# A change to a kernel

A Trainium2 kernel in raw Bass. Each change is traced through the code before it is run; then its result is given, and at the end why.

## The inputs

From the reference program:

~~~python
D_MODEL = 1024
BATCH = 1
SEQ = 512
DEPTH = 2
EPS = 1e-6
DA_HEADS = 8
DA_QK_DIM = 64
DA_V_DIM = 2 * DA_QK_DIM
DA_WIDTH = DA_HEADS * DA_V_DIM
Q_BLOCK = 128
ML_HEADS = 4
ML_QK_DIM = 128
ML_V_DIM = 256
ML_WIDTH = ML_HEADS * ML_V_DIM
ML_CHUNK = 128
CONV_WIDTH = 4
SG_GROUPS = 8
SG_CHUNK = 128
SG_WIDTH = 2 * D_MODEL
SG_GROUP_DIM = SG_WIDTH // SG_GROUPS
EVEN_SIZES = (
    DA_HEADS * 2 * DA_QK_DIM,
    DA_HEADS * 2 * DA_QK_DIM,
    DA_WIDTH,
    DA_WIDTH,
    2 * ML_HEADS * ML_QK_DIM,
    ML_WIDTH,
    ML_HEADS,
    ML_HEADS,
    ML_WIDTH,
    ML_WIDTH,
)
EVEN_IN = sum(EVEN_SIZES)
ODD_SIZES = (SG_WIDTH, SG_WIDTH, SG_WIDTH)
ODD_IN = sum(ODD_SIZES)
DEPTH_2 = 1
N_META = 16
CONV_WIDTH_2 = 3
D_CONV = D_MODEL
CONV_GROUPS = 16
SB_HEAD_DIM = 64
SB_HEADS = 16
D_ATTN = SB_HEADS * SB_HEAD_DIM
N_BRANCH = 2
D_IN = 3 * D_CONV + 3 * D_ATTN + N_BRANCH * D_MODEL
D_FF = 2816
RMS_EPS = 1e-6
_drawn_inputs = setup_inputs
def setup_inputs(seed=0):
    out = dict(first_inputs(seed))
    for name, value in second_inputs(seed + 1).items():
        if name != "x":
            out[name + "_2"] = value
    return out
def setup_inputs(seed=0):
    import zlib
    import numpy as np
    out = dict(_drawn_inputs(seed))
    spreads = {}
    factors = {'l0_b_igate': 64.0,
     'l0_conv_b': 3.16,
     'l0_lambda_q2': 5.565,
     'l0_lambda_k2': 27.493,
     'b_gate_2': 8.0,
     'l0_lambda_q1': 64.0,
     'l0_lambda_k1': 64.0}
    for name, (base, spread) in spreads.items():
        noise = np.random.default_rng([zlib.crc32(name.encode()), seed]).standard_normal(out[name].shape)
        drawn = base * np.exp(spread * noise) if base else spread * noise
        out[name] = __import__('jax').numpy.asarray(drawn.astype(out[name].dtype))
    for name, factor in factors.items():
        out[name] = (out[name] * factor).astype(out[name].dtype)
    return out
~~~

## The kernel

This version passes the check below. Parts that the changes do not touch are left out, as marked.

~~~python
import math
from contextlib import ExitStack
import concourse.bass as bass
from concourse import mybir
ALU = mybir.AluOpType
ACT = mybir.ActivationFunctionType
F32 = mybir.dt.float32
F32R = mybir.dt.float32r
BF16 = mybir.dt.bfloat16
AX_X = mybir.AxisListType.X
P = 128
EPS = 1e-6
# ... lines 13 to 41 left out
):
    _, T, D = x.shape
    KD = D // P
    NT = T // P
    NM = meta_tokens_2.shape[0]
    TF = NM + T
    MA = 4
    A0 = NM - MA
# ... lines 50 to 58 left out
    SG = l1_w_spatial.shape[0]
# ... lines 60 to 90 left out
        for name, src in rows:
# ... lines 92 to 95 left out
    with ExitStack() as ctx:
        def sem(name):
            return ctx.enter_context(nc.semaphore(name))
        def sems(stage, names):
            return {n: sem(f"{stage}_{n}") for n in names.split()}
# ... lines 101 to 116 left out
        ident = sb(const, "ident", [P, P])
        ones = sb(const, "ones", [P, P])
# ... lines 119 to 165 left out
        acc = sb(w_, "acc", [P, TF])
        sq = sb(w_, "sq", [P, 2, TF])
        dg_hi = sb(w_, "dg_hi", [P, NT, P], F32R)
        dg_lo = sb(w_, "dg_lo", [P, NT, P], F32R)
        rbs = sb(w_, "rbs", [P, TF])
        xn = sb(w_, "xn", [P, 2, TF])
# ... lines 172 to 234 left out
        wsp = sb(b_, "wsp", [P, SG, P])
        brow = sb(b_, "brow", [1, SG, P])
        w_ = again(W, NORM_BYTES)
        wspT = sb(w_, "wspT", [P, SG, P])
        bsp = sb(w_, "bsp", [P, SG, P])
# ... lines 240 to 293 left out
        zz = bank("zz", 2)
        tt = bank("tt")
        oo = bank("oo")
        aux = bank("aux")
        rb = bank("rb")
        banks = [pj[:, 0, :], pj[:, 1, :], zz[:, 0, :], zz[:, 1, :], tt[:, 0, :], oo[:, 0, :], aux[:, 0, :], rb[:, 0, :]]
        x_in = [sem(f"x_in{t}") for t in range(NT)]
        raw_in = [sem(f"raw_in{s}") for s in range(NSLOT)]
        hi_done = sem("hi_done")
        lo_done = sem("lo_done")
        tile_done = sem("tile_done")
# ... lines 305 to 311 stand in the diff
        ML = sems("mlstm", "conv_in conv silu_t qk v vturned vtok kturned ktok rows spread dmask enm products weights "
                           "update state den num tanh_o h square sums mean power diag spread_r tanh_z zs y yhi "
                           "ylo")
        SV = sems("spatial", "loaded masked turned half gelu sums mean power")
        SU = sems("gating", "gelu tanh z scaled mixed y yhi ylo")
        MX = sems("mix", "half q k v b c x g conv vturned vtok z log w a turned probsT pv o ychi yclo pc "
                         "meta_step ahi alo pa mhi mlo meta")
        GATE_STEP = {name: i + 1 for i, name in enumerate("f log rows weights turned columns".split())}
        LAM_STEP = {name: i + 1 for i, name in enumerate("dots products exp lam".split())}
        META_STEP = {name: i + 1 for i, name in enumerate(
            "even scores logs weights probs turned probsT values out".split())}
        FF = sems("ffn", "half u conv gelu y yhi ylo sum turned copied")
# ... lines 324 to 327 left out
        MZ = MO + D
        MIX_COLS = (3 * D, 4 * D, 5 * D, 0, D, 2 * D, 6 * D, 7 * D)
        HALF = [slice(0, TA // 2), slice(TA // 2, TA)]
# ... lines 331 to 340 stand in the diff
        def column(name, k=0):
            r, at = col[name]
            return cols[r][:, bass.ds(at + k, 1)]
        block = ctx.enter_context(nc.Block())
        @block.sync
        def _(sp):
            for t in range(NT):
                sp.dma_start(xt[:, t, :], x[0, t * P:(t + 1) * P, :]).then_inc(x_in[t], 16)
            def fetch(n, it, per, src):
                slot, _ = weight_slot(n, it, per)
                sp.wait_ge(lo_done, n + per * it + 1)
                sp.dma_start(raw[:, slot], src).then_inc(raw_in[slot], 16)
            fetch(G_0, 0, 0, weight_tile(l0_w_in, MG))
            with sp.Fori(0, HD) as i:
                for b, c in enumerate(DIFF_COLS):
# ... lines 356 to 391 left out
            for k in range(KD):
                sp.wait_ge(FF["copied"], k + 1)
# ... lines 394 to 397 left out
        def _(pool):
# ... lines 399 to 411 left out
            pool.affine_select(out=mask_meta[:], in_=mask_meta[:], compare_op=ALU.is_ge, fill=MASKED, base=A0 - 1,
                               pattern=[[-1, NM]], channel_multiplier=1).then_inc(S["consts"], 1)
            for r in (1, 2):
                for name, src in ROWS[r]:
                    a = col[name][1]
                    pool.dma_start(vrow[a:a + src.shape[0], r, :], src).then_inc(S["rows_in"], 16)
            pool.dma_start(mt[:, :], meta_tokens_2).then_inc(S["meta_in"], 16)
            def power(mean, done, n, meta=0):
                pool.wait_ge(mean, n)
# ... lines 421 to 426 stand in the diff
                power(DA["mean"], DA["power"], i + 1)
# ... lines 428 to 433 stand in the diff
            pool.dma_start(brow[:], l1_b_spatial.rearrange("(a g) t -> a g t", a=1)).then_inc(SV["loaded"], 16)
# ... lines 435 to 443 stand in the diff
            link = Chain(act, act_chain)
            def split(n, it=0, per=0):
                slot, turn = weight_slot(n, it, per)
# ... lines 447 to 449 left out
            def finished(n, it=0, per=0):
                act.wait_ge(tile_done, n + per * it + NSLOT + 1)
            def squares(q, c0, c1, ready):
# ... lines 453 to 462 stand in the diff
                if meta:
                    act.activation(rbs[:, NM - meta:NM], aux[:, 0, 16:16 + meta], ACT.Copy, scale=scale)
                act.activation(rbs[:, NM:TF], rb[:, 0, :], ACT.Copy, scale=scale).then_inc(N["copied"], 1)
            def round_x(r, c0, c1):
                for k in range(KD):
                    act.wait_ge(N["scaled"], KD * r + k + 1)
                    act.activation(x_hi[:, k, c0:c1], xn[:, k % 2, c0:c1], ACT.Copy).then_inc(N["rounded"], 1)
            for name, src in ROWS[0]:
                a = col[name][1]
                act.dma_start(vrow[a:a + src.shape[0], 0, :], src).then_inc(S["first_in"], 16)
            for j, v in enumerate((l0_lambda_q1, l0_lambda_k1, l0_lambda_q2, l0_lambda_k2)):
                act.dma_start(lamv[:, j, :], v.rearrange("(a d) -> a d", a=1)).then_inc(S["first_in"], 16)
            for j, v in enumerate((l0_b_igate, l0_b_fgate)):
                act.dma_start(bif[:, j:j + 1], v.rearrange("(d a) -> d a", a=1)).then_inc(S["first_in"], 16)
# ... lines 477 to 483 stand in the diff
            split(G_0 + AHEAD)
            finished(G_0)
            act.activation(gate[:], pj[0:2 * HM, 0, :], ACT.Copy).then_inc(G["copied"], 1)
            act.wait_ge(G["copied"], 1)
# ... lines 488 to 510 left out
            def head(hd, par, proj=True, prev=True, prev2=True):
                for b in range(4):
# ... lines 513 to 518 left out
                    if b == 2 and prev2:
                        act.wait_ge(DA["pv"], (hd - 1) * NT)
                        act.activation(osq[:], oo[:, 0, :], ACT.Square).then_inc(DA["square"], 1)
# ... lines 522 to 556 left out
            def ml_head(hd, tail=True):
# ... lines 558 to 581 left out
                act.wait_ge(ML["spread"], hd * 3 + 3)
# ... lines 583 to 587 left out
                act.activation(m_enm[:], oo[:, 0, :], ACT.Exp, scale=-1.0).then_inc(ML["enm"], 1)
# ... lines 589 to 608 left out
            def project(tile0, q, rounds):
                with act.Fori(0, rounds) as i:
                    for f in range(2):
                        for b in range(2):
                            split(tile0 + 2 * f + b + AHEAD, i, 4)
                        finished(tile0 + 2 * f + 1, i, 4)
                        act.wait_ge(N["added"], i * 2 + (added(q) + f))
                        act.activation(sq[:, f, NM:TF], pj[:, f, :], ACT.Square).then_inc(N["squared"], 1)
# ... lines 617 to 625 stand in the diff
                for b in range(2):
                    if b == 0:
                        act.wait_ge(SV["half"], i * 2 + (c // 2 + 1))
                    else:
                        finished(V_0 + c + 1, i, 4)
                    act.activation(gv[:, bass.ds(i * 4 + c, 2), 2 * b:2 * b + 2, :].rearrange("p f t n -> p t f n"),
                                   pj[:, b, :].rearrange("p (t f n) -> p t f n", t=2, f=2),
                                   ACT.Gelu_apprx_tanh).then_inc(SV["gelu"], 1)
# ... lines 634 to 649 left out
            uz(0, 0, 0, prev=False)
            uz(1, 0, 2)
            with act.Fori(1, KD) as i:
                uz(i * 2, i, 0)
# ... lines 654 to 660 stand in the diff
            def logs(pr, e):
                n = NM + (e % NT + 1) * P
                z = zz[:].rearrange("p b n -> p (b n)")[:, 512 - NM:512 - NM + n]
# ... lines 664 to 669 left out
            def weights(pr, e):
                n, j = NM + (e % NT + 1) * P, pr * 8 + e
                act.wait_ge(MX["w"], j + 1)
                need(act, MX["turned"], j)
# ... lines 674 to 754 left out
            for f in range(KD):
                split(W_0 + f + AHEAD)
                for hf in range(2):
# ... lines 758 to 763 left out
                    if f >= 2 and hf == 0:
                        act.wait_ge(N["added"], added(5) + f)
                    ins = act.activation(sq[:, f % 2, sl], pj[:, hf, 0:HN], ACT.Square)
                    ins.then_inc(N["squared"] if hf else MX["meta"], 1)
# ... lines 768 to 808 left out
            for j, m in enumerate(DOWN_ORDER):
                act.wait_ge(FF["sum"], j + 1)
                if j >= 2:
                    act.wait_ge(N["added"], added(7) + j)
                act.activation(sq[:, j % 2, NM:TF], banks[m], ACT.Square).then_inc(N["squared"], 1)
            spread(7)
            for k in range(KD):
                act.wait_ge(FF["turned"], k + 1)
                act.activation(ob[:, :, k * P:(k + 1) * P], pj[:, k % 2, :].rearrange("p (t n) -> p t n", t=NT),
                               ACT.Copy).then_inc(FF["copied"], 1)
        @block.tensor
        def _(pe):
# ... lines 821 to 838 left out
            for t in range(NT):
                pe.wait_ge(x_in[t], 16)
                for k in range(KD):
                    ins = pe.transpose(banks[k][:, t * P:(t + 1) * P], xt[:, t, k * P:(k + 1) * P], ident[:])
                    if t == NT - 1:
                        ins.then_inc(S["turned"], 1)
            pe.wait_ge(S["copied"], 1)
            pe.wait_ge(S["meta_in"], 16)
            for k in range(KD):
                ins = pe.transpose(pj[:, 0, k * NM:(k + 1) * NM], mt[:, k * P:(k + 1) * P], ident[0:NM, 0:NM])
            ins.then_inc(S["turned"], 1)
            pe.wait_ge(S["first_in"], 16 * N_FIRST_LOADS)
            pe.wait_ge(S["rows_in"], 16 * N_ROW_LOADS)
            pe.wait_ge(S["copied"], KD)
            for r, n in enumerate(nrows):
                ins = pe.transpose(pj[:, 1, r * P:r * P + n], vrow[0:n, r, :], ident[0:n, 0:n])
            ins.then_inc(S["turned"], 1)
            def norm_sums(q, meta=0):
                pe.wait_ge(N["added"], added(q) + KD + 1)
                for t in range(NT):
                    ins = pe.matmul(aux[:, 0, t:t + 1], acc[:, NM + t * P:NM + (t + 1) * P], ones[:, 0:1],
                                    start=(t == 0), stop=(t == NT - 1 and not meta), skip_group_check=True)
                if meta:
# ... lines 862 to 879 stand in the diff
                pe.wait_ge(diag, 2 * n)
                pe.matmul(rb[:, 0, :], ones_r[:], lo[:], start=False, stop=True).then_inc(done, 1)
            def norm_spread(q, meta=0):
                if meta:
                    pe.wait_ge(N["diag"], 2 * q + 1)
                    pe.matmul(aux[:, 0, 16:16 + meta], ones[0:meta, :], dgm[0:meta, 0:meta], start=True, stop=True)
                spread_rows(dg_hi, dg_lo, N["diag"], q + 1, N["spread"])
            norm_sums(0)
            norm_spread(0)
            pe.wait_ge(S["lam_step"], LAM_STEP["dots"])
            pe.matmul(aux[:, 0, 8:10], ones[0:1, :], lamd[:], start=True, stop=True).then_inc(S["lam_step"], 1)
            def abreast(ready, products):
                pe.wait_ge(lo_done, products[-1][0] + NSLOT + 1)
                for k in range(KD):
                    ready(k)
                    for n, dst, hi, lo, tok, done in products:
# ... lines 896 to 901 left out
            pe.wait_ge(S["copied"], KD + 2)
# ... lines 903 to 915 left out
            def scores(hd, qt, par):
# ... lines 917 to 922 left out
                for c in range(2):
                    r = slice(c * QD, (c + 1) * QD)
                    ins = pe.matmul(zz[:, c, 0:n], qT[r, par, qt * P:n], kT[r, par, 0:n], start=False, stop=True,
                                    skip_group_check=True)
                ins.then_inc(DA["scores"], 1)
            def turn_probs(hd, qt):
# ... lines 929 to 933 left out
                ins.then_inc(DA["turned"], 1)
# ... lines 935 to 945 left out
            def head(hd, par, proj=True, prev=True, prev2=True):
                for b in range(4):
# ... lines 948 to 960 left out
                    if proj and (b or prev):
                        if b == 0:
                            need(pe, DA["v"], hd)
                        elif b == 1:
                            if prev:
                                pe.wait_ge(DA["zs"], hd)
                            else:
                                pe.wait_ge(G["copied"], 1)
# ... lines 969 to 976 left out
                    if b == 2 and prev2:
                        pe.wait_ge(DA["square"], hd - 1)
                        pe.wait_ge(G["step"], GATE_STEP["columns"])
# ... lines 980 to 1005 left out
            def ml_head(hd, tail=True):
# ... lines 1007 to 1027 left out
                pe.matmul(tt[:, 0, :], m_sel[:], r_iw[:], start=True, stop=True).then_inc(ML["spread"], 1)
                pe.matmul(oo[:, 0, :], m_sel[:], r_mt[:], start=True, stop=True).then_inc(ML["spread"], 1)
                pe.matmul(zz[:, 0, :], m_sel[:], r_nm[:], start=True, stop=True)
                for c in range(NT):
                    ins = pe.matmul(zz[:, 0, c * P:(c + 1) * P], ident_b[:], mask_ge[:], start=False, stop=(c == NT - 1),
                                    skip_group_check=True)
                ins.then_inc(ML["spread"], 1)
# ... lines 1035 to 1081 left out
            def project(tile0, q, banks_free, hi, lo, ready, middle=None):
                def run(i, first):
                    for f in range(2):
                        for b in range(2):
# ... lines 1086 to 1088 left out
                            elif b == 0:
                                pe.wait_ge(N["taken"], i * 2 + (KD * (q // 2) + f - 1))
# ... lines 1091 to 1095 left out
                with pe.Fori(1, KD // 2) as i:
                    run(i, False)
            project(O_0, 1, lambda f: pe.wait_ge(ML["zs"], 2 * HM), y_hi, y_lo,
                    lambda k: pe.wait_ge(DA["ylo"], HD) if k < KD else pe.wait_ge(ML["ylo"], k - KD + 1),
# ... lines 1100 to 1114 stand in the diff
                pe.wait_ge(N["squared"], 3 * KD)
                for k in range(KD):
                    pe.wait_ge(N["split"], KD + k + 1)
                    for t in range(NT):
                        dst = pj[:, t // 2, (t % 2) * 2 * P:(t % 2 + 1) * 2 * P]
                        tok = slice(NM + t * P, NM + (t + 1) * P)
                        pe.matmul(dst, x_hi[:, k, tok], w_hi[:, slot:slot + 2, k, :], start=(k == 0 and t % 2 == 0),
                                  stop=False, skip_group_check=True)
                        pe.matmul(dst, x_lo[:, k, tok], w_hi[:, slot:slot + 2, k, :], start=False, stop=False,
                                  skip_group_check=True)
                        ins = pe.matmul(dst, x_hi[:, k, tok], w_lo[:, slot:slot + 2, k, :], start=False,
                                        stop=(k == KD - 1), skip_group_check=True)
                        if t == 1 and k == KD - 1:
                            ins.then_inc(SV["half"], 1)
                ins.then_inc(tile_done, 2)
            def v_unit(c, i):
# ... lines 1131 to 1133 left out
                for t in range(NT):
                    dst = pj[:, t // 2, (t % 2) * 2 * P:(t % 2 + 1) * 2 * P]
                    tok = slice(NM + t * P, NM + (t + 1) * P)
                    if t % 2 == 0:
                        pe.wait_ge(SV["gelu"], i * 4 + (c - 1 + t // 2))
                    for k in range(KD):
                        pe.matmul(dst, x_hi[:, k, tok], w_hi[:, slot:slot + 2, k, :], start=(k == 0), stop=False)
                        pe.matmul(dst, x_lo[:, k, tok], w_hi[:, slot:slot + 2, k, :], start=False, stop=False)
                        ins = pe.matmul(dst, x_hi[:, k, tok], w_lo[:, slot:slot + 2, k, :], start=False,
                                        stop=(k == KD - 1))
                    if t == 1:
                        ins.then_inc(SV["half"], 1)
                ins.then_inc(tile_done, 2)
            v_first()
            v_unit(2, 0)
# ... lines 1149 to 1154 stand in the diff
                else:
                    pe.wait_ge(SU["gelu"], f)
                product(U_0 + c, i, 4, pj[:, (U_0 + c) % 2, :], xh, xl)
                if not first:
                    pe.wait_ge(SU["z"], f)
                product(U_0 + c + 1, i, 4, pj[:, (U_0 + c + 1) % 2, :], xh, xl)
                pe.wait_ge(SU["scaled"], f + 1)
                for t in range(NT):
                    ins = pe.matmul(zz[:, c // 2, t * P:(t + 1) * P], gvs[:, c // 2, t, :], wspT[:, bass.ds(i, 1), :],
# ... lines 1164 to 1168 left out
                uz(i * 2, i, 0)
                uz(i * 2 + 1, i, 2)
            project(R_0, 3, lambda f: pe.wait_ge(SU["z" if f == (U_0 + 1) % 2 else "gelu"], 2 * KD), s_hi, s_lo,
# ... lines 1172 to 1178 stand in the diff
                    for hf in range(2):
                        free(hf)
                    toks = [slice(at + hf * width, at + (hf + 1) * width) for hf in range(2)]
# ... lines 1182 to 1186 left out
                for hf in range(2):
# ... lines 1188 to 1191 left out
                    dst = pj[:, hf, 0:width]
                    for k in range(KD):
                        pe.matmul(dst, w_hi[:, slot, k, :], hi[:, k, tok], start=(k == 0), stop=False)
# ... lines 1195 to 1197 left out
            def item_scores(pr, e, par):
# ... lines 1199 to 1206 left out
                pe.matmul(zz[:, 1, 0:(qt + 1) * P], s_q[r, par, q0:q0 + P], s_k[r, par, NM:NM + (qt + 1) * P],
                          start=False, stop=True, skip_group_check=True).then_inc(MX["z"], 1)
            def turn_item(pr, e):
# ... lines 1210 to 1215 left out
                ins.then_inc(MX["turned"], 1)
            def item_values(pr, e, par):
                j, c, qt = pr * 8 + e, e // NT, e % NT
                r = slice(c * QD, (c + 1) * QD)
                dst = oo[r, 0, qt * P:(qt + 1) * P]
# ... lines 1221 to 1226 left out
                pe.matmul(dst, s_vmp[:, par, r], s_aTm[:], start=False, stop=True).then_inc(MX["pv"], 1)
# ... lines 1228 to 1319 left out
            for f in range(KD):
                def free(hf):
                    if f == 0:
                        pe.wait_ge(MX["pa"], 3 * KD - 2 + hf)
                    elif hf == 0:
                        pe.wait_ge(MX["meta"], f)
                    else:
                        pe.wait_ge(N["squared"], 5 * KD + f)
                halves(W_0 + f, 0, 0, MX["half"], m_hi, m_lo, 0, HN, free,
# ... lines 1329 to 1335 stand in the diff
                    pe.wait_ge(FF["u"], f * 2 + (hf - 1))
                if first and c == 0:
                    abreast(lambda k: pe.wait_ge(N["split"], 3 * KD + k + 1),
                            [(F_0, pj[:, 0, 0:HN], x_hi, x_lo, slice(A0, A0 + HN), FF["half"]),
                             (F_0, pj[:, 1, 0:HN], x_hi, x_lo, slice(A0 + HN, TF), tile_done),
                             (F_0 + 1, zz[:, 0, :], x_hi, x_lo, real, tile_done)])
                    return
                halves(F_0 + c, i, 4, FF["half"], x_hi, x_lo, A0, HN, free)
                if not first:
                    pe.wait_ge(FF["y"], f - 1)
                product(F_0 + c + 1, i, 4, zz[:, c // 2, :], xh, xl)
# ... lines 1347 to 1374 left out
            for k in range(KD):
                pe.wait_ge(N["residual"], 3 * KD + k + 1)
                if k >= 2:
                    pe.wait_ge(FF["copied"], k - 1)
                for t in range(NT):
                    ins = pe.transpose(pj[:, k % 2, t * P:(t + 1) * P], h[:, k, NM + t * P:NM + (t + 1) * P], ident[:])
                ins.then_inc(FF["turned"], 1)
        @block.vector
        def _(dve):
            link = Chain(dve, dve_chain)
            dve.sem_inc(lo_done, NSLOT)
            link(dve.memset(ones[:], 1.0))
            dve.tensor_copy(ones_r[:], ones[:])
            dve.memset(half[:], -0.5).then_inc(S["ones"], 1)
# ... lines 1389 to 1393 left out
            def add_squares(q, k, c0, c1):
                dve.wait_ge(N["squared"], k + KD * q + 1)
                dve.wait_ge(N["added"], k + (added(q) + 1))
# ... lines 1397 to 1406 stand in the diff
                dve.wait_ge(N["power"], q + 1)
                if meta:
                    dve.tensor_scalar(dgm[0:meta, 0:meta], ident[0:meta, 0:meta], rstd[0:meta, NT:NT + 1], None,
                                      ALU.mult)
                diagonals(dg_hi, dg_lo, N["diag"])
            def diagonals(hi, lo, done):
                link(dve.tensor_copy(rs_hi[:], rstd[:, 0:NT]))
                link(dve.tensor_tensor(rs_lo[:], rstd[:, 0:NT], rs_hi[:].bitcast(F32), ALU.subtract))
                for dst, r in ((hi, rs_hi), (lo, rs_lo)):
# ... lines 1416 to 1427 stand in the diff
                rest_x(r, KD - 1, c0, c1)
            def rest_x(r, k, c0, c1):
                dve.wait_ge(N["rounded"], KD * r + k + 1)
# ... lines 1431 to 1439 stand in the diff
            dve.memset(acc[:], 0.0).then_inc(N["added"], 1)
            for k in range(KD):
                dve.wait_ge(S["turned"], k + 1)
                dve.tensor_copy(h[:, k, NM:TF], banks[k]).then_inc(S["copied"], 1)
# ... lines 1444 to 1446 left out
            dve.wait_ge(S["turned"], KD + 1)
            dve.tensor_copy(h[:, :, 0:NM], pj[:, 0, 0:KD * NM].rearrange("p (k t) -> p k t", k=KD)).then_inc(S["copied"], 1)
            dve.wait_ge(S["turned"], KD + 2)
            for r, n in enumerate(nrows):
                ins = dve.tensor_copy(cols[r][:], pj[:, 1, r * P:r * P + n])
            ins.then_inc(S["copied"], 1)
            for j in range(2):
                link(dve.tensor_tensor(lamp[:, j, :], lamv[:, 2 * j, :], lamv[:, 2 * j + 1, :], ALU.mult))
            dve.tensor_reduce(lamd[:], lamp[:], AX_X, ALU.add).then_inc(S["lam_step"], 1)
# ... lines 1456 to 1458 left out
            dve.wait_ge(S["copied"], KD + 2)
# ... lines 1460 to 1470 left out
            def gate_steps(b):
                if b == 0:
                    dve.wait_ge(G["copied"], 1)
                    dve.tensor_scalar(gi[:], gate[0:HM, :], bif[:, 0:1], None, ALU.add)
                    dve.wait_ge(G["moved_f"], 16)
                    dve.tensor_scalar(gf[:], gf[:], bif[:, 1:2], None, ALU.add).then_inc(G["step"], 1)
                if b == 2:
# ... lines 1478 to 1490 left out
                    dve.tensor_tensor(g_mt[:], gb[:], gm[:], ALU.add).then_inc(G["step"], 1)
            def gate_columns():
# ... lines 1493 to 1501 left out
                dve.wait_ge(G["step"], GATE_STEP["turned"])
# ... lines 1503 to 1521 left out
            def copy_turned(hd, qt):
                j = hd * NT + qt
                dve.wait_ge(DA["turned"], j + 1)
                need(dve, DA["pv"], j)
                dve.tensor_copy(paT[:, 0:qt + 1, :].rearrange("p a b -> p (a b)"),
                                tt[:, 0, 0:(qt + 1) * P]).then_inc(DA["probsT"], 1)
            def head(hd, par, proj=True, prev=True, prev2=True):
                for b in range(4):
                    if b == 3 and prev2:
                        dve.wait_ge(DA["power"], hd - 1)
# ... lines 1532 to 1548 left out
                    if b == 2 and prev2:
                        dve.wait_ge(DA["square"], hd - 1)
                        dve.tensor_copy(o_sb[:], oo[:, 0, :]).then_inc(DA["o"], 1)
                        dve.wait_ge(DA["sums"], hd - 1)
                        dve.tensor_scalar(ms[:, 0:NT], aux[:, 0, 0:NT], 1.0 / P, EPS, ALU.mult,
                                          ALU.add).then_inc(DA["mean"], 1)
                    if b == 3 and prev2:
                        dve.wait_ge(DA["spread"], hd - 1)
# ... lines 1557 to 1562 left out
                    if b == 3 and proj:
# ... lines 1564 to 1566 left out
                        dve.tensor_copy(vtok[:, par].rearrange("p a b -> p (a b)"), aux[:, 0, :]).then_inc(DA["vtok"], 1)
# ... lines 1568 to 1608 left out
            def ml_head(hd, tail=True):
# ... lines 1610 to 1612 left out
                dve.tensor_tensor(m_sel[:], ident[0:GROWS, bass.ds(hd, 1)].to_broadcast([GROWS, P]),
                                  ident[0:GROWS, bass.ds(hd + 32, 1)].to_broadcast([GROWS, P]),
                                  ALU.add).then_inc(ML["rows"], 1)
# ... lines 1616 to 1628 left out
                dve.wait_ge(ML["spread"], hd * 3 + 1)
# ... lines 1630 to 1644 left out
                for v, src in enumerate((rb, aux)):
                    dve.wait_ge(ML["vturned"], hd * 2 + (v + 1))
                    dve.tensor_copy(m_v[:, :, v * P:(v + 1) * P],
                                    src[:, 0, :].rearrange("p (c n) -> p c n", c=NT)).then_inc(ML["vtok"], 1)
# ... lines 1649 to 1676 left out
                dve.tensor_scalar(ms[:, 0:NT], aux[:, 0, 0:NT], 0.25 / (2 * P), EPS, ALU.mult,
                                  ALU.add).then_inc(ML["mean"], 1)
            def ml_diagonals(hd):
                dve.wait_ge(ML["power"], hd + 1)
# ... lines 1681 to 1689 left out
            def project(tile0, q, rounds):
                dve.memset(acc[:], 0.0).then_inc(N["added"], 1)
                with dve.Fori(0, rounds) as i:
                    for f in range(2):
                        for b in range(2):
                            split(tile0 + 2 * f + b + AHEAD, i, 4)
                        dve.wait_ge(N["squared"], i * 2 + (KD * q + f + 1))
                        dve.wait_ge(N["added"], i * 2 + (added(q) + f + 1))
                        dve.tensor_tensor(acc[:, NM:TF], acc[:, NM:TF], sq[:, f, NM:TF], ALU.add).then_inc(N["added"], 1)
            project(O_0, 1, KD // 2)
            mean_squares(1)
# ... lines 1701 to 1711 stand in the diff
                    dve.wait_ge(SV["gelu"], i * 4 + (c + b + 1))
                    for t in (2 * b, 2 * b + 1):
                        v = gv[:, bass.ds(i * 4 + c, 2), t, :]
# ... lines 1715 to 1718 left out
                ins.then_inc(SV["sums"], 1)
                dve.wait_ge(SV["sums"], i * 2 + (c // 2 + 1))
                split(V_0 + c + 1 + AHEAD, i, 4)
            with dve.Fori(0, KD // 2) as i:
                v_unit(0, i)
                v_unit(2, i)
            dve.wait_ge(SV["sums"], KD)
# ... lines 1726 to 1731 stand in the diff
                                  ALU.subtract).then_inc(SU["ylo"], 1)
            def uz(f, i, c, prev=True):
                split(U_0 + c + AHEAD, i, 4)
                if prev:
                    rest_y(f - 1)
                dve.tensor_tensor(gvs[:, c // 2], gv[:, bass.ds(f, 1), :, :].rearrange("p a t n -> p (a t) n"),
                                  rstd[:, 0:NT].unsqueeze(2).to_broadcast([P, NT, P]), ALU.mult).then_inc(SU["scaled"], 1)
                split(U_0 + c + 1 + AHEAD, i, 4)
                dve.wait_ge(SU["tanh"], f + 1)
                dve.scalar_tensor_tensor(zt[:], zt[:], 1.0, pj[:, (U_0 + c + 1) % 2, :], ALU.add,
# ... lines 1742 to 1745 left out
                link(dve.scalar_tensor_tensor(
                    vb[:].rearrange("p (t n) -> p t n", t=NT), zz[:, c // 2, :].rearrange("p (t n) -> p t n", t=NT),
# ... lines 1748 to 1773 left out
            def copy_turned(pr, e):
                j, qt = pr * 8 + e, e % NT
                dve.wait_ge(MX["turned"], j + 1)
                need(dve, MX["pv"], j)
                dve.tensor_copy(s_aTm[:], rb[0:NM, 0, 0:P])
                dve.tensor_copy(s_aT[:, 0:qt + 1, :].rearrange("p a b -> p (a b)"),
                                tt[:, 0, 0:(qt + 1) * P]).then_inc(MX["probsT"], 1)
            def copy_o(pr):
                dve.wait_ge(MX["pv"], pr * 8 + 8)
                dve.tensor_copy(oT[:, bass.ds(pr, 1), MA:TA], oo[:, 0:1, :]).then_inc(MX["o"], 1)
            def gated(g, f, hf, done):
                dve.scalar_tensor_tensor(gates[:, g, f, HALF[hf]], gates[:, g, f, HALF[hf]], 1.0, pj[:, hf, 0:HN],
                                         ALU.add, ALU.mult).then_inc(done, 1)
            def meta_queries(t):
# ... lines 1788 to 1797 left out
                if t == 3:
                    dve.wait_ge(MX["meta_step"], META_STEP["turned"])
                    dve.tensor_copy(s_mT[:], aux[0:NM, 0, 0:HS * MA]).then_inc(MX["meta_step"], 1)
# ... lines 1801 to 1804 left out
            def pair(p, par, kind="in", prev=True, prev2=True):
                for t in range(8):
# ... lines 1807 to 1834 left out
                    if t == 3:
# ... lines 1836 to 1840 left out
                        dve.tensor_copy(s_vt[:, par].rearrange("p a b -> p (a b)"), aux[:, 0, :]).then_inc(MX["vtok"], 1)
# ... lines 1842 to 1887 left out
            for f in range(KD):
# ... lines 1889 to 1898 left out
                dve.tensor_tensor(gates[:, 1, f, :], gates[:, 1, f, :], gates[:, 0, f, :], ALU.add).then_inc(MX["pa"], 1)
            rest_merged(KD - 1)
            dve.memset(acc[:], 0.0).then_inc(N["added"], 1)
# ... lines 1902 to 1908 left out
            def up(f, i, c, first=False):
# ... lines 1910 to 1916 left out
                src, w = taps(0)
                link(dve.tensor_scalar(f_c[:, par, :], src, w, None, ALU.mult))
                for j in range(1, KW2):
                    src, w = taps(j)
# ... lines 1921 to 1952 left out
            dve.memset(acc[:], 0.0).then_inc(N["added"], 1)
            for j, m in enumerate(DOWN_ORDER):
                if j < 2:
                    dve.wait_ge(N["squared"], KD * 7 + j + 1)
# ... lines 1957 to 1984 left out
~~~

## The check

Each version is built for the chip and then run in the instruction-level simulator with its race detector on. The run must end, and the outputs must be finite and agree with the reference within bounds. A version can fail by a data race, a semaphore race, a deadlock, NaN or inf, wrong values, a read of memory that it has not written, or a refusal by the build. The simulator fills memory that was never written with NaN and refuses most reads of bytes that still belong to an earlier tile. The race detector takes semaphore waits and drains, with what follows from them, as order. Queue order serves between TensorE's matmuls and transposes, except in the row-tile case below; on another engine it does not order a compute instruction's write after an earlier compute instruction's read, whatever the distance. It also counts as data races, when nothing orders them, two engines on one PSUM bank and 32-partition quadrant, reads included; two matmuls from different row tiles of one tiling mode into one bank and quadrant; and two Pool instructions in which different Q7 cores both read or both write the same 16 partitions, the cores being counted from each operand's start partition. A wait on an engine's compute instruction covers its earlier compute instructions. Most reads of SBUF or PSUM bytes last written under another tensor's name are refused, padding included.

## Change 1, to the kernel above

~~~diff
--- before.py
+++ after.py
@@ -305,7 +305,7 @@
         act_chain = sem("act_chain")
         dve_chain = sem("dve_chain")
         S = sems("setup", "rows_in first_in meta_in zeros consts ones turned copied lam_step")
-        N = sems("norm", "squared taken added columns summed mean power diag spread copied scaled rounded split residual")
+        N = sems("norm", "squared taken added summed mean power diag spread copied scaled rounded split residual")
         G = sems("gates", "copied moved_f step")
         DA = sems("diff", "qk v vturned vtok tanh zs scores nmax exp probs turned probsT pv square o sums mean power "
                           "diag spread y yhi ylo")
@@ -331,10 +331,9 @@
         FULL = [slice(0, TF // 2), slice(TF // 2, TF)]
         HN, FN = TA // 2, TF // 2
         ROUND_O = ((), (), (), (), (), (0, 1), (2, 3), (4, 5, 6))
-        DIRECT = (2, 4, 6)
-        ADDED = (0, 1, 3, 5, 7)
+        COPIED = (4, 5, 6, 7)
         def added(q):
-            return (KD + 1) * ADDED.index(q)
+            return (KD + 1) * q
         DOWN_ORDER = [KD - 2, KD - 1] + list(range(KD - 2))
         def weight_tile(w, c, r0=0):
             return w[r0:r0 + KD * P, bass.ds(c, P)].rearrange("(k p) n -> p k n", p=P)
@@ -421,6 +420,12 @@
                 if meta:
                     pool.tensor_tensor(rstd[0:meta, NT:NT + 1], ms[0:meta, NT:NT + 1], half[0:meta, 0:1], ALU.pow)
                 pool.tensor_tensor(rstd[:, 0:NT], ms[:, 0:NT], half[:, 0:NT], ALU.pow).then_inc(done, 1)
+            def sum_squares(q, c0):
+                pool.memset(acc[:], 0.0).then_inc(N["added"], 1)
+                for k in range(KD):
+                    pool.wait_ge(N["squared"], KD * q + k + 1)
+                    pool.wait_ge(N["added"], added(q) + k + 1)
+                    pool.tensor_tensor(acc[:, c0:TF], acc[:, c0:TF], sq[:, k % 2, c0:TF], ALU.add).then_inc(N["added"], 1)
             pool.wait_ge(S["ones"], 1)
             power(N["mean"], N["power"], 1)
             with pool.Fori(0, HD) as i:
@@ -428,6 +433,8 @@
             with pool.Fori(0, HM) as i:
                 power(ML["mean"], ML["power"], i + 1)
             power(N["mean"], N["power"], 2)
+            sum_squares(2, NM)
+            power(N["mean"], N["power"], 3)
             pool.wait_ge(ML["ylo"], 2 * HM)
             pool.wait_ge(N["summed"], 2)
             pool.dma_start(wsp[:], l1_w_spatial.rearrange("g t s -> t g s")).then_inc(SV["loaded"], 16)
@@ -435,9 +442,10 @@
             pool.wait_ge(SV["loaded"], 32)
             pool.affine_select(out=wsp[:], in_=wsp[:], compare_op=ALU.is_ge, fill=0.0, base=0,
                                pattern=[[0, SG], [-1, P]], channel_multiplier=1).then_inc(SV["masked"], 1)
-            power(N["mean"], N["power"], 3)
             power(SV["mean"], SV["power"], 1)
             for q, meta in ((3, 0), (4, NM), (5, MA), (6, MA), (7, 0)):
+                if q in (4, 6):
+                    sum_squares(q, 0 if q == 4 else A0)
                 power(N["mean"], N["power"], q + 1, meta)
         @block.scalar
         def _(act):
@@ -453,10 +461,7 @@
                 for k in range(KD):
                     act.wait_ge(*ready(k))
                     if k >= 2:
-                        if q in DIRECT:
-                            act.wait_ge(N["columns"], KD * DIRECT.index(q) + k - 1)
-                        else:
-                            act.wait_ge(N["added"], added(q) + k)
+                        act.wait_ge(N["added"], added(q) + k)
                     act.activation(sq[:, k % 2, c0:c1], h[:, k, c0:c1], ACT.Square).then_inc(N["squared"], 1)
             def spread(q, meta=0, scale=1.0):
                 act.wait_ge(N["spread"], q + 1)
@@ -477,7 +482,6 @@
             squares(0, NM, TF, lambda k: (S["copied"], k + 1))
             for n in range(AHEAD):
                 split(n)
-            spread(0)
             round_x(0, NM, TF)
             act.wait_ge(S["lam_step"], LAM_STEP["products"])
             act.activation(lame[:], aux[:, 0, 8:10], ACT.Exp).then_inc(S["lam_step"], 1)
@@ -617,9 +621,7 @@
                         act.activation(ybuf[:, bass.ds(i * 2 + f, 1), NM:TF], pj[:, f:f + 1, :],
                                        ACT.Copy).then_inc(N["taken"], 1)
             project(O_0, 1, KD // 2)
-            spread(1)
             squares(2, NM, TF, lambda k: (N["residual"], k + 1))
-            spread(2)
             round_x(1, NM, TF)
             def v_unit(c, i):
                 split(V_0 + c + AHEAD, i, 4)
@@ -654,7 +656,6 @@
                 uz(i * 2 + 1, i, 2)
             round_y(2 * KD - 1)
             project(R_0, 3, KD // 2)
-            spread(3)
             squares(4, 0, TF, lambda k: (N["residual"], KD + k + 1))
             spread(4, NM)
             round_x(2, 0, TF)
@@ -862,18 +863,6 @@
                     ins = pe.matmul(aux[0:meta, 0, NT:NT + 1], acc[:, NM - meta:NM], ones[:, 0:1],
                                     start=False, stop=True, skip_group_check=True)
                 ins.then_inc(N["summed"], 1)
-            def block_sums(q, meta=0):
-                for k in range(KD):
-                    pe.wait_ge(N["squared"], KD * q + k + 1)
-                    for t in range(NT):
-                        ins = pe.matmul(aux[:, 0, t:t + 1], sq[:, k % 2, NM + t * P:NM + (t + 1) * P], ones[:, 0:1],
-                                        start=(k == 0 and t == 0), stop=(k == KD - 1 and t == NT - 1 and not meta),
-                                        skip_group_check=True)
-                    if meta:
-                        ins = pe.matmul(aux[0:meta, 0, NT:NT + 1], sq[:, k % 2, NM - meta:NM], ones[:, 0:1],
-                                        start=False, stop=(k == KD - 1), skip_group_check=True)
-                    ins.then_inc(N["columns"], 1)
-                pe.wait_ge(N["columns"], KD * (DIRECT.index(q) + 1))
             def spread_rows(hi, lo, diag, n, done):
                 pe.wait_ge(diag, 2 * n - 1)
                 pe.matmul(rb[:, 0, :], ones_r[:], hi[:], start=True, stop=False)
@@ -1100,15 +1089,8 @@
                     middle=lambda: ml_spread(HM - 1))
             norm_sums(1)
             norm_spread(1)
-            block_sums(2)
+            norm_sums(2)
             norm_spread(2)
-            pe.wait_ge(SV["masked"], 1)
-            for g in range(SG):
-                ins = pe.transpose(zz[:, g // NT, (g % NT) * P:(g % NT + 1) * P], wsp[:, g, :], ident[:])
-            ins.then_inc(SV["turned"], 1)
-            for b, dst in enumerate((tt, oo)):
-                ins = pe.matmul(dst[:, 0, :], ones[0:1, :], brow[:, b * NT:(b + 1) * NT, :], start=True, stop=True)
-            ins.then_inc(SV["turned"], 1)
             def v_first():
                 slot, _ = weight_slot(V_0, 0, 0)
                 pe.wait_ge(lo_done, V_0 + NSLOT + 2)
@@ -1149,6 +1131,13 @@
             with pe.Fori(1, KD // 2) as i:
                 v_unit(0, i)
                 v_unit(2, i)
+            pe.wait_ge(SV["masked"], 1)
+            for g in range(SG):
+                ins = pe.transpose(zz[:, g // NT, (g % NT) * P:(g % NT + 1) * P], wsp[:, g, :], ident[:])
+            ins.then_inc(SV["turned"], 1)
+            for b, dst in enumerate((tt, oo)):
+                ins = pe.matmul(dst[:, 0, :], ones[0:1, :], brow[:, b * NT:(b + 1) * NT, :], start=True, stop=True)
+            ins.then_inc(SV["turned"], 1)
             def uz(f, i, c, first=False):
                 if first:
                     pe.wait_ge(SV["gelu"], 2 * KD)
@@ -1172,7 +1161,7 @@
                     lambda k: pe.wait_ge(SU["ylo"], k + 1))
             norm_sums(3)
             norm_spread(3)
-            block_sums(4, NM)
+            norm_sums(4, NM)
             norm_spread(4, NM)
             def halves(n, it, per, half_done, hi, lo, at, width, free, ready=None, middle=None):
                 if ready:
@@ -1329,7 +1318,7 @@
                        ready=None if f else (lambda k: pe.wait_ge(MX["mlo"], k + 1)))
             norm_sums(5, MA)
             norm_spread(5, MA)
-            block_sums(6, MA)
+            norm_sums(6, MA)
             norm_spread(6, MA)
             def up(f, i, c, first=False):
                 def free(hf):
@@ -1397,10 +1386,7 @@
                 dve.tensor_tensor(acc[:, c0:c1], acc[:, c0:c1], sq[:, k % 2, c0:c1],
                                   ALU.add).then_inc(N["added"], 1)
             def mean_squares(q, meta=0, scale=1.0 / D):
-                if q not in DIRECT:
-                    dve.wait_ge(N["summed"], ADDED.index(q) + 1)
-                else:
-                    dve.wait_ge(N["columns"], KD * (DIRECT.index(q) + 1))
+                dve.wait_ge(N["summed"], q + 1)
                 if meta:
                     dve.tensor_scalar(ms[0:meta, NT:NT + 1], aux[0:meta, 0, NT:NT + 1], scale, EPS, ALU.mult, ALU.add)
                 dve.tensor_scalar(ms[:, 0:NT], aux[:, 0, 0:NT], scale, EPS, ALU.mult, ALU.add).then_inc(N["mean"], 1)
@@ -1416,12 +1402,18 @@
                     dve.tensor_tensor(dst[:], ident[:].unsqueeze(1).to_broadcast([P, NT, P]),
                                       r[:].bitcast(F32).unsqueeze(2).to_broadcast([P, NT, P]),
                                       ALU.mult).then_inc(done, 1)
+            def inverse(q, c0, c1):
+                if q in COPIED:
+                    dve.wait_ge(N["copied"], COPIED.index(q) + 1)
+                    return rbs[:, c0:c1]
+                dve.wait_ge(N["spread"], q + 1)
+                return rb[:, 0, :]
             def scale_x(q, r, name, c0, c1):
-                dve.wait_ge(N["copied"], q + 1)
+                r_rms = inverse(q, c0, c1)
                 for k in range(KD):
                     if k >= 2:
                         dve.wait_ge(N["split"], KD * r + k - 1)
-                    dve.scalar_tensor_tensor(xn[:, k % 2, c0:c1], h[:, k, c0:c1], column(name, k), rbs[:, c0:c1],
+                    dve.scalar_tensor_tensor(xn[:, k % 2, c0:c1], h[:, k, c0:c1], column(name, k), r_rms,
                                              ALU.mult, ALU.mult).then_inc(N["scaled"], 1)
                     if k >= 1:
                         rest_x(r, k - 1, c0, c1)
@@ -1431,9 +1423,9 @@
                 dve.tensor_tensor(x_lo[:, k, c0:c1], xn[:, k % 2, c0:c1], x_hi[:, k, c0:c1].bitcast(F32),
                                   ALU.subtract).then_inc(N["split"], 1)
             def residual(q, r, name, c0, c1, src=lambda k: ybuf[:, k, NM:TF]):
-                dve.wait_ge(N["copied"], q + 1)
+                r_rms = inverse(q, c0, c1)
                 for k in range(KD):
-                    link(dve.scalar_tensor_tensor(xn[:, k % 2, c0:c1], src(k), column(name, k), rbs[:, c0:c1],
+                    link(dve.scalar_tensor_tensor(xn[:, k % 2, c0:c1], src(k), column(name, k), r_rms,
                                                   ALU.mult, ALU.mult))
                     dve.tensor_tensor(h[:, k, c0:c1], h[:, k, c0:c1], xn[:, k % 2, c0:c1],
                                       ALU.add).then_inc(N["residual"], 1)
@@ -1701,11 +1693,6 @@
             residual(1, 0, "post0", NM, TF)
             mean_squares(2)
             scale_x(2, 1, "pre1", NM, TF)
-            dve.wait_ge(SV["turned"], 1)
-            dve.tensor_copy(wspT[:].rearrange("p g t -> p (g t)"), zz[:].rearrange("p b n -> p (b n)"))
-            dve.wait_ge(SV["turned"], 2)
-            dve.tensor_copy(bsp[:, 0:NT, :].rearrange("p g t -> p (g t)"), tt[:, 0, :])
-            dve.tensor_copy(bsp[:, NT:SG, :].rearrange("p g t -> p (g t)"), oo[:, 0, :])
             def v_unit(c, i):
                 split(V_0 + c + AHEAD, i, 4)
                 for b in range(2):
@@ -1726,6 +1713,11 @@
             link(dve.tensor_reduce(vsum[:], vss[:], AX_X, ALU.add))
             dve.tensor_scalar(ms[:, 0:NT], vsum[:], 1.0 / (2 * D), EPS, ALU.mult, ALU.add).then_inc(SV["mean"], 1)
             dve.wait_ge(SV["power"], 1)
+            dve.wait_ge(SV["turned"], 1)
+            dve.tensor_copy(wspT[:].rearrange("p g t -> p (g t)"), zz[:].rearrange("p b n -> p (b n)"))
+            dve.wait_ge(SV["turned"], 2)
+            dve.tensor_copy(bsp[:, 0:NT, :].rearrange("p g t -> p (g t)"), tt[:, 0, :])
+            dve.tensor_copy(bsp[:, NT:SG, :].rearrange("p g t -> p (g t)"), oo[:, 0, :])
             def rest_y(f):
                 dve.wait_ge(SU["yhi"], f + 1)
                 dve.tensor_tensor(s_lo[:, bass.ds(f, 1), :], yb[:].unsqueeze(1), s_hi[:, bass.ds(f, 1), :].bitcast(F32),
~~~

### Trace

1. Hunks in order.
- `N` loses `columns`.
- `DIRECT`/`ADDED` are replaced by `COPIED = (4,5,6,7)`, and `added(q) = 9q` (KD = 8, NT = 4).
- New Pool `sum_squares(q, c0)`: memset of `acc`, then adds of `sq` into `acc`, with `N["added"]` and `N["squared"]`.
- Pool runs `sum_squares(2, NM)` and power 3 before the `wsp`/`brow` loads.
- The old power 3 is removed; `sum_squares` for q = 4 and 6 runs in the last loop.
- ACT `squares` always waits on `added`.
- ACT `spread(0)` to `spread(3)` are removed.
- PE `block_sums` is removed; `norm_sums` serves q = 2, 4, 6.
- The PE `wsp` transposes (`zz`) and `brow` matmuls (`tt`, `oo`) move after the V loop.
- DVE `mean_squares` waits on `summed >= q+1`.
- DVE `inverse` reads `rb` (PSUM) directly for q < 4 and `rbs` otherwise.
- The DVE copies to `wspT`/`bsp` move after the wait on `SV["power"]`.

2. Do the counts hold? Each q gives `added` one memset and 8 adds, 9 in all, so q ends at 9(q+1). PE `norm_sums(q)` waits `added(q)+KD+1` = 9q+9: q=2 waits 27, q=4 waits 45, q=6 waits 63. `summed` now rises once per q, 0 to 7, and DVE waits q+1. Pool's `wait_ge(N["summed"], 2)` is still q=1's sum. `copied` rises only in spread 4, 5, 6, 7, giving 1 to 4, which matches `COPIED.index(q)+1`. All constants agree.

3. Pool memset for q=2: is it ordered after PE's read of `acc` in `norm_sums(1)`? It follows `power(N["mean"], N["power"], 2)`, which waits mean >= 2. DVE raises that after `summed >= 2`, which sits on the last `norm_sums(1)` matmul. The memset is therefore ordered, and its increment (19) follows DVE's adds up to 18. For q=4 the loop has done power q=3 (mean >= 4, summed >= 4). For q=6 it has done power q=5 (mean >= 6). Both close.

4. Pool adds, q=2. k=0 waits squared >= 17 and added >= 19; k=7 waits squared >= 24 and added >= 26, then raises 27. Every Pool write of `acc` waits for the previous one to complete, so the Q7-core rule is met by a semaphore. ACT at k=2 waits added >= 20, which is add k=0 finished reading `sq[:,0]`. ACT k=0 and k=1 overwrite `sq` after `N["residual"]`, which follows q=1's adds. All operands are in SBUF, which is legal on Pool. Column ranges: q=4 uses 0:TF, against PE's read of `acc[:, 0:NM]` = 0:16, and q=6 uses A0:TF, against PE's read of `acc[:, NM-MA:NM]` = 12:16; the memset covers the whole tile.

5. DVE memsets of `acc` after Pool's rounds. `project(R_0, 3)` comes after `mean_squares(2)` (summed >= 3), so PE's read is finished and added has reached 27; the memset gives 28. The q=5 and q=7 memsets follow `mean_squares(4)` and `mean_squares(6)` by the program layout. `acc` is in `w_`, which is reused through `again(W, NORM_BYTES)` for `wspT`/`bsp`. Whether those lie beyond the norm buffers is decided in left-out lines; the name of the offset points past them, and DVE adds into `acc` for q=3 come only after uz.

6. Cycle check on Pool order. `sum_squares(2)` needs ACT `squares(2)`, which needs DVE `residual(1)`, which needs spread >= 2, diag, and power 2, already done on Pool. Power 3 needs mean >= 3, from PE `norm_sums(2)`, from Pool's adds. PE waits on `SV["masked"]` only after the V loop, and Pool reaches the loads after power 3. No cycle forms. For q=4, ACT needs residual 3, which needs power 4, issued before `sum_squares(4)`. No cycle there either.

7. Removed waits of `block_sums`: the trailing `wait_ge(columns)` ordered only PE against PE on `aux`. In `norm_spread(4, NM)` the meta matmul into `aux[:,0,16:32]` waits diag, which follows DVE's `aux` read through mean and power. In `norm_sums(4)`, `start=(t == 0)` clears the bank bits on all quadrants, and the meta column then overwrites. The write of `aux` by `norm_sums(2)` against DVE's `mean_squares(1)` read is ordered by added >= 27, which follows residual and mean 1.

8. Direct read of `rb`. The `scalar_tensor_tensor` has one PSUM tensor input for scale_x (`h` in SBUF) and for residual (`ybuf` in SBUF, q = 1, 3). Shapes are [128,512] against NM:TF = 512 columns. The operand is legal. The later PE write into `rb` must follow DVE's last read.
- q=1 to `norm_spread(2)`: PE waits diag from DVE, which comes after `residual(1)`; the wait on that instruction covers the earlier ones.
- q=2 to `norm_spread(3)`, and q=3 to `norm_spread(4)`: likewise through diag.
- q=0: the next PE write of `rb` is in the head code, left out. PE's gate product `abreast` waits per k on a ready signal, printed at other sites as `N["split"]`; split k=7 follows the last `rb` read. `G["copied"]` and the head waits follow that product.
- `rb` is banks[7] in the setup, and DVE's copy of it precedes `norm_sums(0)` through added >= 9.

9. Scale argument. `spread(q, meta, scale=1.0)`: the removed calls 0 to 3 carried no scale, so `rbs` equalled `rb`, and the values are unchanged.

10. Waits lost with ACT `spread(0)`, that is spread >= 1. `round_x(0)` waits scaled, which follows spread >= 1 on DVE. The `lame` read of `aux[:,0,8:10]` waits `lam_step`, which follows PE's matmul; PE issued that after diag, so after DVE's `aux` read. For spread(1), `squares(2)` waits residual. For spread(3), `squares(4)` waits residual >= 9. All are covered. ACT's later write of `rbs` in spread(4) has no earlier reader now.

11. The moved PE block. It writes `zz`, `tt`, `oo` after the V loop; their earlier readers in the mLSTM phase finished before `project(O_0)` (`ML["zs"]`, `ML["ylo"]`). The next PE write of `zz[:, c//2]` in uz waits `SU["scaled"] >= f+1`. For f=0 that is DVE's `gvs` multiply, issued after the moved copies on DVE, so the wait covers the `zz` read and the `wspT` write that PE reads. `bsp` is read by DVE later in uz with a write-to-read on the same engine; between them DVE has `wait_ge(SU["tanh"], f+1)`, which depends on ACT and not on the copies. The left-out lines 1742 to 1745 precede the `zz` read in `vb`, which needs PE's matmul to finish; that matmul waited scaled >= 1, which covers the `bsp` copies. The wait on `SU["mixed"]` is not printed, but the `zz` read requires it. `tt` and `oo` are next written in the mix phase, after several DVE-signalled waits.

12. `wsp`/`brow` lifetime: they now live in `b_` until after the V loop. They are declared with the layer-1 buffers; whether `gv` or `ybuf` overlap them is decided in left-out lines. The V loop writes `gv`, which would be a separate name in the same phase. The loads now wait behind power 3, later than before, so they cannot overrun residual(1)'s `ybuf` reads. The later PE read is the exposed side: if `wsp` shares bytes with a buffer written during the V loop, the read is stale. No printed line shows such sharing.

13. Is DVE's `rstd` read for diagonals 2 ordered before Pool's SV power writes `rstd`? SV mean comes from DVE after the diagonals, so it is. Power 3 writes `rstd` after mean >= 3, which follows diagonals 1.

14. Weighing: the printed counts agree and every printed hazard closes on a wait. The riskiest new access is PE's late read of `wsp`/`brow` and DVE's direct `rb` read at q=0, closed by `SV["masked"]` and the per-k split waits. The residual risk lies in unseen aliasing of `b_`. The forecast is a pass.

Verdict before the run: it passes the check (chance of passing: 62 in 100).

### Result

The version failed with a data race.

~~~text
RaceCondition: Single-core race (core 0)
READ(ybuf_101) without proper synchronization with prior op WRITE(ybuf_101) which is Activation instruction #333, but this READ is only synchronized with Activation instructions through #332.
Prior Instruction I-1597 : ACT Activation out=[dt.float32@ybuf_101_set:R[Activation_tmp_1595][[4224, 128], [1, 512]]] in=[dt.float32@pj_set+512:[[1024, 128], [1, 512]], 0, 1, 0] func=ActivationFunctionType.Copy  update:S[norm_taken]++1
Current Instruction I-11352 : DVE TensorScalarPtr out=[dt.float32@xn_98_set+544:[[1056, 128], [1, 512]]] in=[dt.float32@ybuf_101_set+3712:[[4224, 128], [1, 512]], dt.float32@cols0_56_set+63:[[91, 128], [1, 1]], dt.float32@rb_set:[[512, 128], [1, 512]]] op0=AluOpType.mult reverse0=False op1=AluOpType.mult reverse1=False apply_transpose=False is_tensor_scalar_addr=False is_scalar_tensor_tensor=True is_tensor_tensor_scan=False negate_second_output=False  update:S[dve_chain]++1
~~~

## Trying a fix

The message's current operation is `residual(1)` on DVE at k = 7: its `ybuf` offset 3712 is 7 * 528 + 16, and it reads `rb`. The prior write is ACT's last `ybuf` Copy in `project`, #333, from `pj` offset 512 (f = 1), raising `taken`. DVE is synchronized only through #332, in code order the Square just before, whose `squared` increment leads to the sums and `spread`. Formerly `spread(1)` followed that Copy, so `copied` >= 2 covered it. Deleting that call and letting `inverse` wait on `spread` opened the race; q = 3 has the same slip. The repair must order both residuals after their final Copy. Each projection raises `taken` KD = 8 times, so the counts are 8 and 16. Waiting in `residual` keeps direct `rb` reads; q = 5 and 7 keep `copied`.

~~~diff
--- before.py
+++ after.py
@@ -1424,4 +1424,6 @@
                                   ALU.subtract).then_inc(N["split"], 1)
             def residual(q, r, name, c0, c1, src=lambda k: ybuf[:, k, NM:TF]):
+                if q not in COPIED:
+                    dve.wait_ge(N["taken"], KD * (q // 2 + 1))
                 r_rms = inverse(q, c0, c1)
                 for k in range(KD):
~~~

Waiting for `taken` 8 and 16 covers the last ACT Copy of each projection and therefore all earlier ones. ACT reaches those Copies without needing the residual, so no cycle forms, and the q = 3 increments come after the q = 1 ones. PE's own offset KD * (q // 2) supports the counts. The remaining risk is a second fault behind the first: Pool's sums for q = 4 and 6, or bytes shared with `wsp` and `brow`, which are now read after the V loop. Chance of passing: 80 in 100.

The patched version passed the check.

The run confirms that waits for 8 and 16 on `taken` satisfy the check; the patched version was not run on a chip. The patch cures the fault and keeps the direct `rb` reads. It gives up letting early `ybuf` blocks be read before the last Copy. The q = 3 wait closes the same gap, but no run tested it alone.

## Why change 1 failed

By the check's rule, a wait on an engine's compute instruction covers that engine's earlier compute instructions, not a later one. `dve.wait_ge(N["copied"], q + 1)` protected the read before the change.

The Trainium skill, "Trainium Architecture — The Big Picture", says engines synchronize only through semaphores, so the order is missing on a chip too. The long chain likely lets the Copy finish first; not run.

The trace in hindsight. Step 10 went wrong: "Waits lost with ACT `spread(0)`... All are covered." It listed only what ACT stopped waiting for, and never what the removed `N["copied"]` increments had told DVE about ACT's earlier writes. Step 8 noted "`ybuf` in SBUF, q = 1, 3" for legality, then checked only later writes of `rb`. It assumed that `N["spread"]` could stand in for `N["copied"]` for every operand of `residual`.

The printed code showed the gap: the diff's context has the Copy into `ybuf` with `then_inc(N["taken"], 1)` just before the removed `spread(1)`, and no printed DVE line of the failing version waits on `taken`. Following `N["spread"]` back to its last ACT instruction ends at the Square.

Step 14's "every printed hazard closes on a wait" does not hold for q = 1 and q = 3. The counts in steps 2 to 5 recount correctly. The trace named no second fault, and the patched version showed none.

To carry over. When a consumer's wait moves from one engine's semaphore to another's, list every operand it reads that the first engine wrote, every operand it writes that the first engine read or wrote, and every PSUM bank and 32-partition quadrant that both access, reads included, and follow the new chain back to the last instruction it covers on that engine. Such an access issued after that instruction needs some other order before the consumer, for example its own wait.
